# A change to a kernel

A Trainium2 kernel in Tile. Each change is traced through the code before it is run; then its result is given, and at the end why.

## The inputs

From the reference program:

~~~python
D_MODEL = 2048
BATCH = 1
SEQ = 256
DEPTH = 2
N_MIXERS = 4
HEAD_DIM = 128
N_SB_HEADS = D_MODEL // HEAD_DIM
N_FOX_HEADS = D_MODEL // HEAD_DIM
SWA_HEAD_DIM = 64
N_SWA_HEADS = D_MODEL // SWA_HEAD_DIM
N_SWA_KV_HEADS = N_SWA_HEADS // 8
WINDOW = 128
MLA_HEADS = D_MODEL // 128
Q_LORA = D_MODEL // 4
KV_LORA = D_MODEL // 8
QK_NOPE = 128
QK_ROPE = 64
V_HEAD = 128
ROPE_THETA = 10000.0
MEM_LEN = 256
MEM_HEADS = 4
MEM_HEAD_DIM = 128
D_FF = ((8 * D_MODEL // 3 + 255) // 256) * 256
CONV_WIDTH = 3
NUM_BUCKETS = 32
MAX_DISTANCE = 128
Q_BLOCK = 128
EPS = 1e-6
SB_W = N_SB_HEADS * HEAD_DIM
FOX_W = N_FOX_HEADS * HEAD_DIM
SWA_W = N_SWA_HEADS * SWA_HEAD_DIM
SWA_KV_W = N_SWA_KV_HEADS * SWA_HEAD_DIM
MLA_W = MLA_HEADS * V_HEAD
MEM_W = MEM_HEADS * MEM_HEAD_DIM
kernel_name = 'hybrid_interleaved_sb_fox_swa_mla'
~~~

The reference program's inputs, by name, type and shape:

~~~text
x: float32 [1, 256, 2048]
mem: float32 [1, 256, 2048]
positions: int32 [1, 256]
rel_bias: float32 [32, 32]
attn_norm: float32 [2, 2048]
mem_norm: float32 [2, 2048]
w_mem_kv: float32 [2, 2048, 1024]
ffn_norm: float32 [2, 2048]
ffn_w_up: float32 [2, 2048, 11264]
ffn_conv_w: float32 [2, 3, 11264]
ffn_conv_b: float32 [2, 11264]
ffn_w_down: float32 [2, 5632, 2048]
final_norm: float32 [2048]
sb_w_in: float32 [1, 2048, 6656]
sb_w_out: float32 [1, 2560, 2048]
fox_w_in: float32 [1, 2048, 6672]
fox_b_f: float32 [1, 16]
fox_w_out: float32 [1, 2560, 2048]
swa_w_in: float32 [0, 2048, 3072]
swa_sinks: float32 [0, 32]
swa_w_out: float32 [0, 2560, 2048]
mla_w_in: float32 [0, 2048, 1344]
mla_q_norm: float32 [0, 512]
mla_w_uq: float32 [0, 512, 3072]
mla_kv_norm: float32 [0, 256]
mla_w_ukv: float32 [0, 256, 4096]
mla_w_out: float32 [0, 2560, 2048]
~~~

## The kernel

This version passes the check below.

~~~python
from contextlib import ExitStack
import concourse.bass as bass
import concourse.tile as tile
from concourse import mybir
from concourse._compat import with_exitstack
F32 = mybir.dt.float32
F32R = mybir.dt.float32r
BF16 = mybir.dt.bfloat16
AF = mybir.ActivationFunctionType
ALU = mybir.AluOpType
AX = mybir.AxisListType
P = 128
T = 256
HD = 128
MH = 4
EPS = 1e-6
SCALE = HD ** -0.5
NEG = -1e30
CW = 1024
SPARE = 7
AHEAD = 2
RAW = 7
def thirds(nf):
    a = (nf + 2) // 3
    b = (nf - a + 1) // 2
    return [a, b, nf - a - b]
class Nothing:
    def __getattr__(self, name):
        return self
    def __call__(self, *args, **kwargs):
        return self
    def __getitem__(self, key):
        return self
class Ordered:
    def __init__(self, tc, engine):
        self.tc, self.engine, self.last = tc, engine, None
    def __getattr__(self, name):
        op = getattr(self.engine, name)
        def issue(*args, **kwargs):
            r = op(*args, **kwargs)
            if self.last is not None:
                self.tc.add_manual_dep(r.ins, self.last,
                                       mybir.DependencyInfo(mybir.DependencyClass.NoSync,
                                                            mybir.DependencyReason.DATA), reason="order")
            self.last = r.ins.name
            return r
        return issue
class Late:
    def __init__(self, trunk, items, lo, hi):
        self.trunk, self.items, self.lo, self.hi = trunk, items, lo, hi
    def __len__(self):
        return self.hi - self.lo
    def __iter__(self):
        for i in range(self.lo, self.hi):
            self.trunk.need(self.items, i + 1)
            yield self.items[i]
class Trunk:
    def __init__(self, ctx, tc, a, out, chunks):
        self.a, self.out = a, out
        self.KT = a["xT"].shape[1]
        self.NH = a["wq0"].shape[0]
        self.NF = a["wg0"].shape[0]
        self.chunks, self.dry = (chunks, False) if chunks is not None else ([], True)
        if self.dry:
            no = Nothing()
            self.sp = self.act = self.dve = self.pool = self.pe = no
            self.cp = self.rawp = self.whp = self.wlp = self.slots = no
            self.pairp = self.vp = self.sm = self.rp = self.acc = self.zp = self.misc = no
        else:
            nc = tc.nc
            self.sp, self.act, self.dve, self.pool, self.pe = (
                Ordered(tc, e) for e in (nc.sync, nc.scalar, nc.vector, nc.gpsimd, nc.tensor))
            pool = lambda n, b, **k: ctx.enter_context(tc.tile_pool(name=n, bufs=b, **k))
            psum = dict(space=bass.MemoryType.PSUM)
            self.cp = pool("const", 1)
            self.rawp = pool("raw", RAW)
            self.whp = pool("wh", AHEAD + 1)
            self.wlp = pool("wl", AHEAD + 1)
            self.slots = pool("slots", MH + max(self.NH, self.KT) + SPARE)
            self.pairp = pool("pair", 3)
            self.vp = pool("v", 1)
            self.sm = pool("small", 2)
            self.rp = pool("rp", 2)
            self.acc = pool("acc", 4, **psum)
            self.zp = pool("zp", 1, **psum)
            self.misc = pool("misc", 2, **psum)
        self.n = 0
        self.bg = []
        self.chunk = self.loaded = self.copied = 0
        self.raws, self.ws, self.subs = {}, {}, []
    def nm(self, s):
        self.n += 1
        return f"{s}_{self.n}"
    def slot(self, dt=F32R, n=2 * T):
        return self.slots.tile([P, 2 * T], dt, tag="slot", name=self.nm("s"))[:, :n]
    def pair(self, dt=F32):
        return self.pairp.tile([P, 2, 384], dt, tag="pair", name=self.nm("p"))
    def small(self, tag, shape):
        return self.sm.tile(shape, F32, tag=tag, name=self.nm(tag))
    def acc_bank(self):
        return self.acc.tile([P, 2 * T], F32, tag="acc", name=self.nm("acc"))
    def misc_bank(self):
        return self.misc.tile([P, 2 * T], F32, tag="misc", name=self.nm("misc"))
    def pair_bank(self):
        return self.zp.tile([P, 2, 2 * T], F32, tag="zp", name=self.nm("zp"))
    def load(self, name, shape):
        t = self.cp.tile(shape, F32, tag=name, name=name)
        self.act.dma_start(t, self.a[name])
        return t
    def filled(self, name, value, n=P):
        t = self.cp.tile([P, n], F32, tag=name, name=name)
        self.pool.memset(t, value)
        return t
    def triangle(self, name, dt, op, inside, outside, cm, step, blocks=(0,)):
        n = (blocks[-1] + 1) * P
        t = self.slot(F32, n)
        self.pool.memset(t, inside)
        for b in blocks:
            d = t[:, b * P:(b + 1) * P]
            self.pool.affine_select(out=d, in_=d, compare_op=op, fill=outside, base=0, pattern=[[step, P]],
                                    channel_multiplier=cm)
        r = self.cp.tile([P, n], dt, tag=name, name=name)
        self.dve.tensor_copy(r, t)
        return r
    def consts(self):
        self.gains = self.load("gains", [P, 7, self.KT])
        self.mhalf = self.filled("mhalf", -0.5, 2)
        warm = self.small("ms", [P, 2])
        self.act.copy(warm, self.mhalf)
        self.ones = self.filled("ones", 1.0)
        self.ident = self.filled("ident", 0.0)
        self.pool.affine_select(out=self.ident, in_=self.ident, compare_op=ALU.not_equal, fill=1.0, base=0,
                                pattern=[[-1, P]], channel_multiplier=1)
    def late_consts(self):
        cp = self.cp
        self.cw = self.load("convw", [P, 2, 3, 2 * self.NF])
        self.cb = self.load("convb", [P, 2, 2 * self.NF])
        self.bf = self.load("bf", [P, P])
        self.identb = cp.tile([P, P], BF16, tag="identb", name="identb")
        self.dve.tensor_copy(self.identb, self.ident)
        self.negones = cp.tile([P, P], F32R, tag="negones", name="negones")
        self.dve.tensor_scalar(out=self.negones, in0=self.ones, scalar1=-1.0, scalar2=None, op0=ALU.mult)
        yield
        self.negL = self.triangle("negL", F32R, ALU.is_ge, -1.0, 0.0, 1, -1)
        yield
        self.mstrict = self.triangle("mstrict", BF16, ALU.is_gt, 0.0, NEG, -1, 1, (0, 2))
        yield
        self.mcausal = self.triangle("mcausal", BF16, ALU.is_ge, 0.0, NEG, 1, -1, (0, 1))
        yield
        self.U = self.triangle("U", F32, ALU.is_ge, 1.0, 0.0, -1, 1)
        self.fsum = cp.tile([P, P], F32, tag="fsum", name="fsum")
        self.pool.memset(self.fsum, 0.0)
        for r in (0, 32, 64):
            for i in range(2):
                d = self.fsum[:, r:r + self.NH]
                self.pool.affine_select(out=d, in_=d, compare_op=ALU.not_equal, fill=1.0, base=-i * self.NH,
                                        pattern=[[-1, self.NH]], channel_multiplier=1)
        self.sel = cp.tile([P, self.NH], BF16, tag="sel", name="sel")
        self.pool.memset(self.sel, 0.0)
        for b in (0, 32, 64):
            self.pool.affine_select(out=self.sel, in_=self.sel, compare_op=ALU.not_equal, fill=1.0,
                                    base=-b, pattern=[[-1, self.NH]], channel_multiplier=1)
    def spawn(self, gen, delay=-1):
        self.bg.append([0, gen])
        if delay < 0:
            self.step(self.bg[-1])
        else:
            self.bg[-1][0] = delay
    def step(self, job):
        try:
            job[0] += next(job[1]) or 0
        except StopIteration:
            self.bg.remove(job)
    def tick(self):
        for job in list(self.bg):
            if job[0] > 0:
                job[0] -= 1
            else:
                self.step(job)
        for sub in self.subs:
            sub()
        self.subs = []
    def need(self, res, n):
        while len(res) < n:
            self.tick()
    def drain(self):
        while self.bg:
            self.tick()
    def load_chunk(self, i, pieces=1):
        src = self.chunks[i]
        n = src.shape[-1]
        raw = self.rawp.tile([P, CW], F32, tag="raw", name=self.nm("raw"))[:, :n]
        for j in range(pieces):
            s = slice(j * n // pieces, (j + 1) * n // pieces)
            self.sp.dma_start(raw[:, s], src[:, s])
        self.raws[i] = raw
    def split_chunk(self, i, pieces=1):
        raw = self.raws.pop(i)
        n = raw.shape[-1]
        wh = self.whp.tile([P, CW], F32R, tag="wh", name=self.nm("wh"))[:, :n]
        wl = self.wlp.tile([P, CW], F32R, tag="wl", name=self.nm("wl"))[:, :n]
        def low(s=slice(0, n)):
            self.dve.tensor_tensor(out=wl[:, s], in0=raw[:, s], in1=wh[:, s].bitcast(F32), op=ALU.subtract)
        if pieces == 1:
            self.act.copy(wh, raw)
            self.subs.append(low)
        for j in range(pieces if pieces > 1 else 0):
            s = slice(j * n // pieces, (j + 1) * n // pieces)
            self.act.copy(wh[:, s], raw[:, s])
            low(s)
        self.ws[i] = (wh, wl)
    def stream(self, src):
        if self.dry:
            self.chunks.append(src)
            return Nothing(), Nothing()
        i = self.chunk
        self.chunk += 1
        last = len(self.chunks)
        last_load = min(i + AHEAD + RAW, self.loaded + 2, last)
        while self.loaded < last_load:
            self.load_chunk(self.loaded)
            self.loaded += 1
        while self.copied < min(i + AHEAD + 1, last):
            self.split_chunk(self.copied)
            self.copied += 1
        return self.ws.pop(i)
    def mm(self, out, l, r, start=False, stop=False):
        self.pe.matmul(out, l, r, start=start, stop=stop, skip_group_check=True)
    def mm3(self, out, lh, ll, rh, rl, start, stop):
        self.mm(out, lh, rh, start, False)
        self.mm(out, lh, rl, False, False)
        self.mm(out, ll, rh, False, stop)
    def colmm(self, ps, w, c0, acts, start, stop):
        wh, wl = w
        for i, x in enumerate(acts):
            s = slice((c0 + i) * P, (c0 + i + 1) * P)
            last = stop and i == len(acts) - 1
            self.mm(ps, wh[:, s], x, start and i == 0, last)
            self.mm(ps[:, :T], wl[:, s], x[:, :T], False, last)
            if i % 4 == 3 or i == len(acts) - 1:
                self.tick()
    def col_job(self, src, acts):
        per = CW // P
        for c in range(0, len(acts), per):
            part = acts[c:c + per]
            w = self.stream(src[:, c * P:(c + len(part)) * P])
            if c == 0:
                ps = self.acc_bank()
            self.colmm(ps, w, 0, part, c == 0, c + per >= len(acts))
        return ps
    def row_job(self, src, acts, before=None):
        nch = src.shape[0]
        for c in range(nch):
            wh, wl = self.stream(src[c])
            if before:
                before(c + 2)
            if c == 0:
                pss = [self.acc_bank() for _ in range(2)]
            for i in range(2):
                x = acts[2 * c + i]
                s = slice(i * 512, (i + 1) * 512)
                for b in range(2):
                    self.mm3(pss[b], x[:, b * P:(b + 1) * P], x[:, T + b * P:T + (b + 1) * P],
                             wh[:, s], wl[:, s], c == i == 0, c == nch - 1 and i == 1)
                self.tick()
        return pss
    def high(self, dst, src):
        self.act.copy(dst, src)
    def low(self, dst, src, high):
        self.dve.tensor_tensor(out=dst, in0=src, in1=high.bitcast(F32), op=ALU.subtract)
    def gain_high(self, dst, x, g):
        self.act.activation(dst[:, :T], x, AF.Copy, scale=g)
    def gain_low(self, dst, x, g):
        self.dve.scalar_tensor_tensor(out=dst[:, T:], in0=x, scalar=g, in1=dst[:, :T].bitcast(F32),
                                      op0=ALU.mult, op1=ALU.subtract)
    def new_ssq(self):
        return [self.rp.tile([P, T], F32, tag="ssq", name=self.nm("ssq"), bufs=1)]
    def square(self, ssq, x, k, pool=False):
        sq = ssq[0] if k == 0 else self.slot(F32, T)
        if pool:
            self.pool.tensor_tensor(out=sq, in0=x, in1=x, op=ALU.mult)
        else:
            self.act.activation(sq, x, AF.Square)
        return sq
    def add_square(self, ssq, sq, k, pool=False, keep=False):
        last = k == self.KT - 1
        if k > 0 and not (keep and last):
            (self.pool if pool else self.dve).tensor_tensor(out=ssq[0], in0=ssq[0], in1=sq, op=ALU.add)
        if last:
            ssq.append(sq if keep else None)
    def rnorm(self, ssq, res, scaled=False):
        while len(ssq) < 2:
            yield
        if ssq[1] is None:
            yield 1
        ps = self.misc_bank()
        parts = [sq for sq in ssq if sq is not None]
        for i, sq in enumerate(parts):
            for b in range(2):
                self.mm(ps[:, b:b + 1], sq[:, b * P:(b + 1) * P], self.ones[:, 0:1], i == b == 0, i == len(parts) - 1)
        yield
        ms = self.small("ms", [P, 2])
        self.dve.tensor_scalar(out=ms, in0=ps[:, 0:2], scalar1=1.0 / (self.KT * P), scalar2=EPS,
                               op0=ALU.mult, op1=ALU.add)
        rcol = self.small("rcol", [P, 2])
        self.pool.tensor_tensor(out=rcol, in0=ms, in1=self.mhalf, op=ALU.pow)
        yield
        self.rB_ps = ps = self.misc_bank()
        for b in range(2):
            self.mm(ps[:, b * P:(b + 1) * P], rcol[:, b:b + 1].to_broadcast([P, P]), self.ident, b == 0, True)
        yield
        rB = self.rp.tile([P, T], F32, tag="rB", name=self.nm("rB"))
        self.act.copy(rB, ps[:, :T])
        got = [rcol, rB]
        if scaled:
            rBs = self.rp.tile([P, T], F32, tag="rBs", name=self.nm("rBs"), bufs=1)
            self.dve.tensor_scalar(out=rBs, in0=rB, scalar1=SCALE, scalar2=None, op0=ALU.mult)
            got.append(rBs)
        res.extend(got)
    def halves(self, ps, rB):
        t = self.slot(F32, T)
        self.act.copy(t, ps[:, T:])
        self.dve.tensor_tensor(out=t, in0=ps[:, :T], in1=t, op=ALU.add)
        self.dve.tensor_tensor(out=t, in0=t, in1=rB, op=ALU.mult)
        return t
    def scaled_split(self, dst, ps, res, i):
        while len(res) <= i:
            yield
        t = self.halves(ps, res[i])
        yield
        self.high(dst[:, :T], t)
        yield
        self.low(dst[:, T:], t, dst[:, :T])
    def row_split(self, dst, pss, res):
        while not res:
            yield
        rcol = res[0]
        for b in range(2):
            s = rcol[:, b:b + 1]
            self.act.activation(dst[:, b, 0], pss[b], AF.Copy, scale=s)
            yield
            self.dve.scalar_tensor_tensor(out=dst[:, b, 1], in0=pss[b], scalar=s, in1=dst[:, b, 0].bitcast(F32),
                                          op0=ALU.mult, op1=ALU.subtract)
    def tri_values(self, v, hs, a_h, a_l, os_):
        ps = self.misc_bank()
        for i in range(2):
            q = ps[:, i * T:(i + 1) * T]
            h, l = a_h[:, i], a_l[:, i]
            self.mm3(q, v[:, 0, 0, hs[i]], v[:, 0, 1, hs[i]], h[:, :T], l[:, :T], i == 0, True)
            self.mm3(q[:, P:], v[:, 1, 0, hs[i]], v[:, 1, 1, hs[i]], h[:, T:], l[:, T:], False, True)
        yield from self.outputs(ps, os_)
    def outputs(self, ps, os_):
        yield
        for i, o in enumerate(os_):
            self.high(o[:, :T], ps[:, i * T:(i + 1) * T])
        yield
        for i, o in enumerate(os_):
            self.low(o[:, T:], ps[:, i * T:(i + 1) * T], o[:, :T])
    def sb_pair(self, qs, ks, v, hs, os_):
        z = self.pair_bank()
        for i in range(2):
            q, k = qs[i], ks[i]
            self.mm3(z[:, i, :T], k[:, :P], k[:, T:T + P], q[:, :T], q[:, T:], True, True)
            self.mm3(z[:, i, T:384], k[:, P:T], k[:, T + P:], q[:, P:T], q[:, T + P:], False, True)
        zz = z[:, :, :384]
        yield
        sp = self.pair()
        self.act.activation(sp, zz, AF.Abs)
        yield
        self.act.activation(sp, sp, AF.Exp, scale=-1.0)
        yield
        self.act.activation(sp, sp, AF.Ln, bias=1.0)
        yield
        self.dve.scalar_tensor_tensor(out=sp, in0=zz, scalar=0.0, in1=sp, op0=ALU.max, op1=ALU.add)
        yield
        for b in (0, 2):
            d = sp[:, :, b * P:(b + 1) * P]
            self.pool.affine_select(out=d, in_=d, compare_op=ALU.is_gt, fill=0.0, base=0,
                                    pattern=[[0, 2], [1, P]], channel_multiplier=-1)
        yield
        sh, sl = self.pair(F32R), self.pair(F32R)
        self.high(sh, sp)
        yield
        self.low(sl, sp, sh)
        yield 1
        for i in range(2):
            for s in (sh[:, i], sl[:, i]):
                self.mm(z[:, i, :384], self.negL, s, stop=True)
                self.mm(z[:, i, P:T], self.negones, s[:, T:], stop=True)
            self.mm(z[:, i, :384], self.identb, self.mstrict, stop=True)
        yield
        w = self.pair()
        self.act.activation(w, zz, AF.Exp)
        yield
        ah, al = self.pair(F32R), self.pair(F32R)
        self.high(ah, w)
        yield
        self.low(al, w, ah)
        yield
        yield from self.tri_values(v, hs, ah, al, os_)
    def softmax(self, s, w, parts):
        n = len(parts)
        nmx, den, rec = (self.small(t, [P, 4]) for t in ("nmx", "den", "rec"))
        for i, (h, c) in enumerate(parts):
            self.dve.tensor_reduce(out=nmx[:, i:i + 1], in_=s[:, h, c], axis=AX.X, op=ALU.max, negate=True)
        yield
        for i, (h, c) in enumerate(parts):
            self.act.activation(w[h][:, c], s[:, h, c], AF.Exp, bias=nmx[:, i:i + 1], accum_out=den[:, i:i + 1])
        yield
        self.dve.reciprocal(rec[:, :n], den[:, :n])
        for i, (h, c) in enumerate(parts):
            self.dve.tensor_scalar(out=w[h][:, c], in0=w[h][:, c], scalar1=rec[:, i:i + 1], scalar2=None,
                                   op0=ALU.mult)
        yield 1
    def fox_gates(self, xg, res):
        KT, NH = self.KT, self.NH
        n = KT * NH
        raw = self.slot(F32, n).rearrange("p (k h) -> p k h", h=NH)
        self.sp.dma_start(raw, self.a["wf"])
        while len(res) < 3:
            yield
        rcol = res[0]
        W = 2 * NH
        wfs = []
        for k in range(0, KT, 4):
            wf = self.slot()
            parts = wf.rearrange("p (k r a h) -> p k r a h", k=4, a=2, h=NH)
            src = raw[:, k:k + 4].unsqueeze(2).to_broadcast([P, 4, P // W, NH])
            self.high(parts[:, :, :, 0], src)
            yield
            self.low(parts[:, :, :, 1], src, parts[:, :, :, 0])
            wfs.append(wf)
        yield
        ps = self.misc_bank()
        for k in range(KT):
            self.mm(ps, wfs[k // 4][:, k % 4 * P:(k % 4 + 1) * P], xg[k], k == 0, k == KT - 1)
            if k % 4 == 3:
                yield
        fall = self.slot(F32)
        self.act.copy(fall, ps)
        yield
        ps = self.misc_bank()
        for b in range(2):
            for i in range(2):
                self.mm(ps[:, b * P:(b + 1) * P], fall[:, i * T + b * P:i * T + (b + 1) * P], self.fsum,
                        b == i == 0, i == 1)
        yield
        f, e, low = (self.slot(F32, T).rearrange("p (b r) -> p b r", b=2) for _ in range(3))
        for b in range(2):
            self.dve.scalar_tensor_tensor(out=f[:, b], in0=ps[:, b * P:(b + 1) * P], scalar=rcol[:, b:b + 1],
                                          in1=self.bf, op0=ALU.mult, op1=ALU.add)
        yield
        self.act.activation(e, f, AF.Abs)
        self.act.activation(e, e, AF.Exp, scale=-1.0)
        yield
        self.act.activation(e, e, AF.Ln, bias=1.0)
        self.dve.scalar_tensor_tensor(out=low, in0=f, scalar=0.0, in1=f, op0=ALU.max, op1=ALU.subtract)
        yield
        self.dve.tensor_tensor(out=e, in0=e, in1=low, op=ALU.add)
        yield
        ps = self.misc_bank()
        self.mm(ps[:, :P], e[:, 0], self.U, True, True)
        self.mm(ps[:, P:T], e[:, 0], self.ones, False, False)
        self.mm(ps[:, P:T], e[:, 1], self.U, False, True)
        yield
        c, rest = self.slot(F32, T), self.slot(F32, T)
        self.act.copy(c, ps[:, :T])
        yield
        hi, mid = self.slot(BF16, T), self.slot(BF16, T)
        c3 = self.cp.tile([P, 384], BF16, tag="c3", name="c3")
        self.dve.tensor_copy(hi, c)
        self.dve.tensor_tensor(out=rest, in0=c, in1=hi, op=ALU.subtract)
        self.dve.tensor_copy(mid, rest)
        yield
        self.dve.tensor_tensor(out=c3[:, :T], in0=rest, in1=mid, op=ALU.subtract)
        self.dve.tensor_copy(c3[0:32, :T], hi[0:32])
        self.dve.tensor_copy(c3[32:64, :T], mid[32:64])
        self.dve.tensor_copy(c3[:, T:], c3[:, :P])
        n3 = self.cp.tile([P, T], BF16, tag="n3", name="n3")
        self.dve.tensor_scalar(out=n3, in0=c3[:, :T], scalar1=-1.0, scalar2=None, op0=ALU.mult)
        self.gates = [c3, n3]
    def fox_pair(self, qs, ks, v, hs, os_, h0):
        while not self.gates:
            yield
        c3, n3 = self.gates
        s = self.pair_bank()
        q0, q1, d = slice(0, P), slice(P, T), slice(T, 384)
        for i in range(2):
            q, k, z = qs[i], ks[i], s[:, i]
            sel = self.sel[:, h0 + i:h0 + i + 1]
            self.mm3(z[:, :T], q[:, q1], q[:, T + P:], k[:, :T], k[:, T:], True, True)
            self.mm3(z[:, d], q[:, q0], q[:, T:T + P], k[:, q0], k[:, T:T + P], False, True)
            self.mm(z[:, :T], n3[:, q1], sel.to_broadcast([P, T]), stop=True)
            self.mm(z[:, d], n3[:, q0], sel.to_broadcast([P, P]), stop=True)
            self.mm(z[:, :384], sel.to_broadcast([P, P]), c3, stop=True)
            self.mm(z[:, P:384], self.identb, self.mcausal, stop=True)
        yield
        w = self.pair()
        yield from self.softmax(s, [w[:, i] for i in range(2)],
                                [(i, c) for i in range(2) for c in (slice(0, T), d)])
        pt = self.pair_bank()
        for i in range(2):
            for dst, src in ((0, 2), (1, 0), (2, 1)):
                self.pe.transpose(pt[:, i, dst * P:(dst + 1) * P], w[:, i, src * P:(src + 1) * P], self.ident)
        yield
        ph, pl = self.pair(F32R), self.pair(F32R)
        self.high(ph, pt[:, :, :384])
        yield
        self.low(pl, pt[:, :, :384], ph)
        yield
        yield from self.tri_values(v, hs, ph, pl, os_)
    def mem_pair(self, qs, h0, os_):
        s = self.pair_bank()
        for i in range(2):
            q, k = qs[i], self.memk[h0 + i]
            for b in range(2):
                self.mm3(s[:, i, b * T:(b + 1) * T], q[:, b * P:(b + 1) * P], q[:, T + b * P:T + (b + 1) * P],
                         k[:, :T], k[:, T:], b == 0, True)
        yield
        w = [self.slot(F32) for _ in range(2)]
        yield from self.softmax(s, w, [(i, slice(b * T, (b + 1) * T)) for i in range(2) for b in range(2)])
        pt = self.pair_bank()
        for i in range(2):
            for m in range(2):
                for b in range(2):
                    self.pe.transpose(pt[:, i, m * T + b * P:m * T + (b + 1) * P],
                                      w[i][:, b * T + m * P:b * T + (m + 1) * P], self.ident)
        yield
        ph, pl = [self.slot() for _ in range(2)], [self.slot() for _ in range(2)]
        for i in range(2):
            self.high(ph[i], pt[:, i])
        yield
        for i in range(2):
            self.low(pl[i], pt[:, i], ph[i])
        yield
        ps = self.misc_bank()
        for i in range(2):
            hs = slice((h0 + i) * HD, (h0 + i + 1) * HD)
            for m in range(2):
                mt = slice(m * T, (m + 1) * T)
                self.mm3(ps[:, i * T:(i + 1) * T], self.memv[:, m, 0, hs], self.memv[:, m, 1, hs],
                         ph[i][:, mt], pl[i][:, mt], i == m == 0, m == 1)
        yield from self.outputs(ps, os_)
    def mem_load(self, l, xm):
        KT = self.KT
        ssq = self.new_ssq() if l == 0 else None
        raws = {}
        for k in range(0, KT + 4, 2):
            if k < KT:
                raws[k] = self.slot(F32)
                self.sp.dma_start(raws[k], self.a["memT"][:, k:k + 2, :].rearrange("p a t -> p (a t)"))
            if k < 4:
                yield 2
                continue
            for j in range(2):
                m = k - 4 + j
                src = raws[k - 4][:, j * T:(j + 1) * T]
                g = self.gains[:, 2 + l, m:m + 1]
                t = self.slot()
                self.gain_high(t, src, g)
                if l == 0:
                    self.add_square(ssq, self.square(ssq, src, m, True), m, True)
                yield
                self.gain_low(t, src, g)
                xm.append(t)
            if l == 0:
                yield
        if l == 0:
            res = []
            yield 6
            yield from self.rnorm(ssq, res)
            self.mrcol = self.cp.tile([P, 2], F32, tag="mrcol", name="mrcol")
            self.mrB = self.cp.tile([P, T], F32, tag="mrB", name="mrB")
            yield
            self.dve.tensor_copy(self.mrcol, res[0])
            self.dve.tensor_copy(self.mrB, res[1])
            self.mres.extend([self.mrcol, self.mrB])
    def mem_kv(self, l, xm):
        a = self.a
        self.need(xm, self.KT)
        self.memk = []
        for h in range(MH):
            ps = self.col_job(a[f"wmk{l}"][h], xm)
            t = self.cp.tile([P, 2 * T], F32R, tag=f"memk{h}", name=self.nm("memk"))
            self.spawn(self.scaled_split(t, ps, self.mres, 1))
            self.memk.append(t)
        pss = self.row_job(a[f"wmv{l}"], xm)
        self.memv = self.cp.tile([P, 2, 2, 512], F32R, tag="memv", name=self.nm("memv"))
        self.spawn(self.row_split(self.memv, pss, self.mres))
    def mixer(self, l, ssq, before=None):
        a, xg = self.a, self.xg
        os_, om, xm, res = [], [], [], []
        self.spawn(self.rnorm(ssq, res, True), 15 if before else 2)
        self.spawn(self.mem_load(l, xm), 12 if before else 3)
        if l == 1:
            self.spawn(self.fox_gates(xg, res), 0)
        for g in range(self.NH // 4):
            pss = self.row_job(a[f"wv{l}"][g], xg, before if g == 0 else None)
            if before and g == 0:
                self.spawn(self.late_consts())
            v = self.vp.tile([P, 2, 2, 512], F32R, tag="v", name=self.nm("v"))
            self.spawn(self.row_split(v, pss, res))
            for p in range(2):
                qs, ks, hs, oo = [], [], [], []
                for i in range(2):
                    h = 4 * g + 2 * p + i
                    for name, dst, r in (("wq", qs, 2), ("wk", ks, 1)):
                        ps = self.col_job(a[f"{name}{l}"][h], xg)
                        dst.append(self.slot())
                        self.spawn(self.scaled_split(dst[-1], ps, res, r))
                    hs.append(slice((2 * p + i) * HD, (2 * p + i + 1) * HD))
                    oo.append(self.slot())
                os_.extend(oo)
                if l == 0:
                    self.spawn(self.sb_pair(qs, ks, v, hs, oo), 2)
                else:
                    self.spawn(self.fox_pair(qs, ks, v, hs, oo, 4 * g + 2 * p), 2)
            if g == 0:
                self.mem_kv(l, xm)
        for p in range(MH // 2):
            qs, oo = [], []
            for i in range(2):
                ps = self.col_job(a[f"wqm{l}"][2 * p + i], xg)
                qs.append(self.slot())
                self.spawn(self.scaled_split(qs[-1], ps, res, 2))
                oo.append(self.slot())
            om.extend(oo)
            self.spawn(self.mem_pair(qs, 2 * p, oo), 2 if p else 3)
        return os_, om
    def project(self, parts, done):
        for n0 in range(0, self.KT, 4):
            pss = []
            for i, (src, per, acts) in enumerate(parts):
                last = i == len(parts) - 1
                for j in range(0, 4, per):
                    w = self.stream(src(n0 + j))
                    for m in range(per):
                        if i == 0:
                            pss.append(self.acc_bank())
                        self.colmm(pss[j + m], w, m * len(acts), acts, i == 0, last)
                        if last:
                            self.spawn(self.add_to_x(n0 + j + m, pss[j + m], done))
    def add_to_x(self, n, ps, done):
        x = self.x[:, n]
        for half in (ps[:, T:], ps[:, :T]):
            self.dve.tensor_tensor(out=x, in0=half, in1=x, op=ALU.add)
        if done:
            yield
            yield from done(n)
    def next_norm(self, g):
        ssq = self.new_ssq()
        def done(n):
            x, gain = self.x[:, n], self.gains[:, g, n:n + 1]
            self.gain_high(self.xg[n], x, gain)
            sq = self.square(ssq, x, n)
            yield
            self.gain_low(self.xg[n], x, gain)
            self.add_square(ssq, sq, n)
        return ssq, done
    def final_norm(self):
        ssq = self.new_ssq()
        def done(n):
            x = self.x[:, n]
            sq = self.square(ssq, x, n)
            self.act.activation(x, x, AF.Copy, scale=self.gains[:, 6, n:n + 1])
            if n < self.KT - 1:
                yield
            self.add_square(ssq, sq, n, keep=True)
        return ssq, done
    def conv(self, ps, rn, l, j):
        while len(rn) < 2:
            yield
        u = self.halves(ps, rn[1])
        yield
        w = lambda t: self.cw[:, l, t, j:j + 1]
        c = self.slot(F32, T)
        self.act.activation(c, u, AF.Identity, scale=w(2), bias=self.cb[:, l, j:j + 1])
        yield
        for d in (1, 2):
            self.dve.scalar_tensor_tensor(out=c[:, d:], in0=u[:, :T - d], scalar=w(2 - d), in1=c[:, d:],
                                          op0=ALU.mult, op1=ALU.add)
        yield
        return c
    def gate(self, ps, rn, l, j, out):
        s = yield from self.conv(ps, rn, l, j)
        self.act.activation(s, s, AF.Silu)
        out.append(s)
    def value(self, ps, rn, l, j, gate, hid):
        c = yield from self.conv(ps, rn, l, self.NF + j)
        while not gate:
            yield
        self.dve.tensor_tensor(out=c, in0=c, in1=gate[0], op=ALU.mult)
        yield
        h = self.slot()
        self.high(h[:, :T], c)
        yield
        self.low(h[:, T:], c, h[:, :T])
        hid.append(h)
    def ffn(self, l, ssq):
        a = self.a
        rn, hid = [], []
        self.spawn(self.rnorm(ssq, rn), 2)
        lo = up = 0
        for t, n in enumerate(thirds(self.NF)):
            while up < min(lo + n + 2, self.NF):
                g = []
                self.spawn(self.gate(self.col_job(a[f"wg{l}"][up], self.xg), rn, l, up, g))
                self.spawn(self.value(self.col_job(a[f"wu{l}"][up], self.xg), rn, l, up, g, hid))
                up += 1
            c = min((n + 1) // 2, CW // P)
            src = a[f"wd{l}{t}"]
            done = None
            if t == 2:
                ssq, done = self.next_norm(1) if l == 0 else self.final_norm()
            first, rest = Late(self, hid, lo, lo + c), Late(self, hid, lo + c, lo + n)
            self.project([(lambda m: src[m][:, :c * P], 1, first), (lambda m: src[m][:, c * P:], 1, rest)],
                         done)
            lo += n
        return ssq
    def start(self):
        KT = self.KT
        ssq = self.new_ssq()
        def fetch(p):
            if 2 * p < KT:
                self.sp.dma_start(self.x[:, 2 * p:2 * p + 2], self.a["xT"][:, 2 * p:2 * p + 2])
        def prepare(p):
            for k in (2 * p, 2 * p + 1) if 2 * p < KT else ():
                x, g = self.x[:, k], self.gains[:, 0, k:k + 1]
                self.gain_high(self.xg[k], x, g)
                self.gain_low(self.xg[k], x, g)
                self.add_square(ssq, self.square(ssq, x, k, k < 4 or k % 2 == 1), k, True)
        if not self.dry:
            for c in range(5):
                fetch(c)
                self.load_chunk(c, 2 if c == 0 else 1)
            for p in range(5, KT // 2):
                fetch(p)
        for c in range(2):
            prepare(c)
            if not self.dry:
                self.split_chunk(c, 2)
        self.loaded, self.copied = 5, 2
        return ssq, prepare
    def run(self):
        KT = self.KT
        self.x = self.cp.tile([P, KT, T], F32, tag="x", name="x")
        xg = self.cp.tile([P, KT, 2 * T], F32R, tag="xg", name="xg")
        self.xg = [xg[:, k] for k in range(KT)]
        self.gates, self.mres = [], []
        self.consts()
        ssq, before = self.start()
        half = min(8, self.NH)
        for l in range(2):
            os_, om = self.mixer(l, ssq, before if l == 0 else None)
            ssq, done = self.next_norm(4 + l)
            wo, wom = self.a[f"wo{l}"], self.a[f"wom{l}"]
            parts = [(lambda n: wo[n][:, :half * P], 1, os_[:half])]
            if self.NH > half:
                parts.append((lambda n: wo[n][:, half * P:], 1, os_[half:]))
            parts.append((lambda n: wom[n // 2], 2, om))
            self.project(parts, done)
            ssq = self.ffn(l, ssq)
        res = []
        self.drain()
        self.spawn(self.rnorm(ssq, res))
        self.drain()
        rB = self.rB_ps[:, :T].unsqueeze(1)
        n = 0
        for w in (1, 2, 3, 3, 3, 2, 2):
            xs = self.x[:, n:n + w]
            self.dve.tensor_tensor(out=xs, in0=xs, in1=rB.to_broadcast([P, w, T]), op=ALU.mult)
            self.sp.dma_start(self.out[:, n:n + w], xs)
            n += w
@with_exitstack
def trunk_kernel(ctx, tc, arrays, out):
    order = Trunk(ctx, tc, arrays, out, None)
    order.run()
    Trunk(ctx, tc, arrays, out, order.chunks).run()
def pack(i):
    import numpy as np
    f = {k: np.asarray(v) for k, v in i.items()}
    D = f["x"].shape[-1]
    KT = D // P
    NH = D // HD
    FF = f["ffn_w_down"].shape[1]
    NF = FF // P
    MW = MH * HD
    def cols(w):
        K, N = w.shape
        return np.ascontiguousarray(w.reshape(K // P, P, N // P, P).transpose(2, 1, 0, 3)).reshape(N // P, P, K)
    def rows(w):
        K, N = w.shape
        t = w.reshape(K // (2 * P), 2, P, N // 512, 512).transpose(3, 0, 2, 1, 4)
        return np.ascontiguousarray(t).reshape(N // 512, K // (2 * P), P, 1024)
    def act(x):
        return np.ascontiguousarray(x[0].T.reshape(KT, P, T).transpose(1, 0, 2))
    def vec(g):
        return g.reshape(g.shape[:-1] + (-1, P))
    o = {"xT": act(f["x"]), "memT": act(f["mem"])}
    g = np.concatenate([f["attn_norm"], f["mem_norm"], f["ffn_norm"], f["final_norm"][None]])
    o["gains"] = np.ascontiguousarray(vec(g).transpose(2, 0, 1))
    o["convw"] = np.ascontiguousarray(vec(f["ffn_conv_w"]).transpose(3, 0, 1, 2))
    o["convb"] = np.ascontiguousarray(vec(f["ffn_conv_b"]).transpose(2, 0, 1))
    bf = np.zeros((P, P), np.float32)
    for r in (0, 32, 64):
        bf[:, r:r + NH] = f["fox_b_f"]
    o["bf"] = bf
    fox = f["fox_w_in"][0]
    o["wf"] = np.ascontiguousarray(fox[:, 3 * D:3 * D + NH].reshape(KT, P, NH).transpose(1, 0, 2))
    for l, (w, wo, qm) in enumerate(((f["sb_w_in"][0], f["sb_w_out"][0], 3 * D),
                                     (fox, f["fox_w_out"][0], 3 * D + NH))):
        o[f"wq{l}"] = cols(w[:, :D])
        o[f"wk{l}"] = cols(w[:, D:2 * D])
        o[f"wv{l}"] = rows(w[:, 2 * D:3 * D])
        o[f"wqm{l}"] = cols(w[:, qm:qm + MW])
        kv = f["w_mem_kv"][l]
        o[f"wmk{l}"] = cols(kv[:, :MW])
        o[f"wmv{l}"] = rows(kv[:, MW:])[0]
        o[f"wo{l}"] = cols(wo[:D])
        m = cols(wo[D:])
        o[f"wom{l}"] = np.ascontiguousarray(m.reshape(KT // 2, 2, P, MW).transpose(0, 2, 1, 3)).reshape(KT // 2, P, 2 * MW)
        up = f["ffn_w_up"][l]
        o[f"wg{l}"] = cols(up[:, :FF])
        o[f"wu{l}"] = cols(up[:, FF:])
        lo = 0
        for t, n in enumerate(thirds(NF)):
            o[f"wd{l}{t}"] = cols(f["ffn_w_down"][l][lo * P:(lo + n) * P])
            lo += n
    return o
def kernel(**inputs):
    import numpy as np
    import concourse.bacc as bacc
    from concourse.bass_utils import run_bass_kernel_spmd
    arrays = pack(inputs)
    nc = bacc.Bacc("TRN2", target_bir_lowering=False, num_devices=1)
    aps = {k: nc.dram_tensor(f"in_{k}", v.shape, mybir.dt.from_np(v.dtype), kind="ExternalInput").ap()
           for k, v in arrays.items()}
    shape = arrays["xT"].shape
    out = nc.dram_tensor("out_y", shape, F32, kind="ExternalOutput").ap()
    with tile.TileContext(nc) as tc:
        trunk_kernel(tc, aps, out)
    r = run_bass_kernel_spmd(nc, [{f"in_{k}": v for k, v in arrays.items()}], core_ids=[0])
    y = r.results[0]["out_y"]
    KT = shape[1]
    return np.ascontiguousarray(y.transpose(1, 0, 2).reshape(KT * P, T).T)[None]
~~~

## The check

Each version is built for the chip and then run in the instruction-level simulator with its race detector on. The run must end, and the outputs must be finite and agree with the reference within bounds. A version can fail by a data race, a semaphore race, a deadlock, NaN or inf, wrong values, a read of memory that it has not written, or a refusal by the build. The simulator fills memory that was never written with NaN and refuses most reads of bytes that still belong to an earlier tile. Tile gives a tile its slot at its first write; tiles of one tag take their slots in the order in which the code first writes them, while other ready work may be reordered; a deadlock over slots is found when the kernel is built. The race detector takes semaphore waits and drains, with what follows from them, as order. Queue order serves between TensorE's matmuls and transposes, except in the row-tile case below; on another engine it does not order a compute instruction's write after an earlier compute instruction's read, whatever the distance. It also counts as data races, when nothing orders them, two engines on one PSUM bank and 32-partition quadrant, reads included; two matmuls from different row tiles of one tiling mode into one bank and quadrant; and two Pool instructions in which different Q7 cores both read or both write the same 16 partitions, the cores being counted from each operand's start partition. A wait on an engine's compute instruction covers its earlier compute instructions. Most reads of SBUF or PSUM bytes last written under another tensor's name are refused, padding included.

## Change 1, to the kernel above

~~~diff
--- before.py
+++ after.py
@@ -230,6 +230,10 @@
         self.mm(out, lh, rh, start, False)
         self.mm(out, lh, rl, False, False)
         self.mm(out, ll, rh, False, stop)
+    def two_mm3(self, a, b, start):
+        for n, (i, j) in enumerate(((1, 3), (1, 4), (2, 3))):
+            for m, p in enumerate((a, b)):
+                self.mm(p[0], p[i], p[j], start and n == m == 0, n == 2)
     def colmm(self, ps, w, c0, acts, start, stop):
         wh, wl = w
         for i, x in enumerate(acts):
@@ -292,7 +296,7 @@
         while len(ssq) < 2:
             yield
         if ssq[1] is None:
-            yield 1
+            yield 2
         ps = self.misc_bank()
         parts = [sq for sq in ssq if sq is not None]
         for i, sq in enumerate(parts):
@@ -346,8 +350,8 @@
         for i in range(2):
             q = ps[:, i * T:(i + 1) * T]
             h, l = a_h[:, i], a_l[:, i]
-            self.mm3(q, v[:, 0, 0, hs[i]], v[:, 0, 1, hs[i]], h[:, :T], l[:, :T], i == 0, True)
-            self.mm3(q[:, P:], v[:, 1, 0, hs[i]], v[:, 1, 1, hs[i]], h[:, T:], l[:, T:], False, True)
+            self.two_mm3((q, v[:, 0, 0, hs[i]], v[:, 0, 1, hs[i]], h[:, :T], l[:, :T]),
+                         (q[:, P:], v[:, 1, 0, hs[i]], v[:, 1, 1, hs[i]], h[:, T:], l[:, T:]), i == 0)
         yield from self.outputs(ps, os_)
     def outputs(self, ps, os_):
         yield
@@ -360,8 +364,8 @@
         z = self.pair_bank()
         for i in range(2):
             q, k = qs[i], ks[i]
-            self.mm3(z[:, i, :T], k[:, :P], k[:, T:T + P], q[:, :T], q[:, T:], True, True)
-            self.mm3(z[:, i, T:384], k[:, P:T], k[:, T + P:], q[:, P:T], q[:, T + P:], False, True)
+            self.two_mm3((z[:, i, :T], k[:, :P], k[:, T:T + P], q[:, :T], q[:, T:]),
+                         (z[:, i, T:384], k[:, P:T], k[:, T + P:], q[:, P:T], q[:, T + P:]), True)
         zz = z[:, :, :384]
         yield
         sp = self.pair()
@@ -488,8 +492,8 @@
         for i in range(2):
             q, k, z = qs[i], ks[i], s[:, i]
             sel = self.sel[:, h0 + i:h0 + i + 1]
-            self.mm3(z[:, :T], q[:, q1], q[:, T + P:], k[:, :T], k[:, T:], True, True)
-            self.mm3(z[:, d], q[:, q0], q[:, T:T + P], k[:, q0], k[:, T:T + P], False, True)
+            self.two_mm3((z[:, :T], q[:, q1], q[:, T + P:], k[:, :T], k[:, T:]),
+                         (z[:, d], q[:, q0], q[:, T:T + P], k[:, q0], k[:, T:T + P]), True)
             self.mm(z[:, :T], n3[:, q1], sel.to_broadcast([P, T]), stop=True)
             self.mm(z[:, d], n3[:, q0], sel.to_broadcast([P, P]), stop=True)
             self.mm(z[:, :384], sel.to_broadcast([P, P]), c3, stop=True)
@@ -625,7 +629,7 @@
                 self.spawn(self.scaled_split(qs[-1], ps, res, 2))
                 oo.append(self.slot())
             om.extend(oo)
-            self.spawn(self.mem_pair(qs, 2 * p, oo), 2 if p else 3)
+            self.spawn(self.mem_pair(qs, 2 * p, oo), 2 if p else 4)
         return os_, om
     def project(self, parts, done):
         for n0 in range(0, self.KT, 4):
~~~

### Trace

1. Hunks in order:
   - `two_mm3` is added: six matmuls alternating between two tuples (out, lh, ll, rh, rl).
   - `rnorm`: `yield 1` becomes `yield 2`. It moves the statistics matmuls, `ms`, `rcol`, `rB` and the misc banks one tick.
   - `tri_values`: two `mm3` calls are interleaved in one misc bank.
   - `sb_pair`: likewise, in `z[:, i]`, one zp bank per i.
   - `fox_pair`: likewise, in `s[:, i]`.
   - `mixer`: the first `mem_pair` gets delay 4 instead of 3. It moves zp, slot and misc uses.

2. Operand indices. `mm3` issues lh·rh, lh·rl, ll·rh. In the tuple, 1 is lh, 2 is ll, 3 is rh and 4 is rl, so (1,3), (1,4), (2,3) are the same products. Argument order matches `mm(out, l, r, start, stop)`. Operands, dtypes and shapes are those of the removed calls.

3. Start flags in `sb_pair` and `fox_pair`. Does b's first matmul meet stale bits? `start and n == m == 0` is true only for a's first matmul. By the Trainium skill's PSUM page that clears the whole 2 KiB bank's bits in the written quadrants. b then writes columns 256 to 383 with clear bits and overwrites; its next two add. a's next two add to columns 0 to 255, bits set. i=1 lies in the other bank with its own start. Later negL, sel and mask matmuls find all 384 columns set. Closed.

4. `tri_values` overlaps: a covers q[0:256], b covers q[128:256]. For i=0, a's first clears and writes; b's first finds bits set in 128..255 and adds, as intended. The rest add. For i=1, start is False; columns 256..511 are still clear from i=0, so a's first overwrites and b adds onto it. Only the sum order differs. The matmuls stay in order on TensorE through `Ordered`, and all contract 128 rows. Closed.

5. `rnorm`, layer 0. Tag ssq has `bufs=1`. Can the mem ssq be written in the code before the main ssq is read?
   - `row_job` has 8 chunks with 2 ticks each, ticks 1 to 16. Prepare(7) runs at c=5, so `ssq` has length 2 after tick 10.
   - rnorm, delay 15, steps at tick 16 and yields 2. Ticks 17 and 18 count down; tick 19 issues the matmuls reading ssq (18 before).
   - mem_load, delay 12, steps at 13 (k=0, yield 2), at 16 (k=2, yield 2), and at 19 (k=4): `self.square(ssq, src, m, True)` writes the mem ssq.
   Both land on tick 19. `for job in list(self.bg)` follows spawn order, and rnorm is spawned first, so the read is written first. The Pool write waits on a TensorE read whose own inputs are earlier Pool adds. No cycle; the margin is now list order alone, but it is deterministic.

6. Accumulator banks there, 4 slots. rcol is at tick 20, rB_ps at 21, `res` at 22. `row_split` reads pss[0] at 22 and 23, pss[1] at 23 and 24. The first wq job takes ticks 17 to 20 (third bank), wk takes 21 to 24 (fourth), and the fifth bank is first written after tick 24. Every reader of pss[0] is already in the code. Closed.

7. Mem statistics, layer 0. k=4..18 take three ticks each, 19 to 42. Tick 43 yields 6, tick 50 yields 2, then matmuls at 53, rcol 54, rB_ps 55, rB 56, `mres` 57. Group 0 ends at tick 48; wmk jobs end at 52, 56, 60, 64. Banks for heads 0 to 2 are held at most; head 0 is released from 57, before head 3 starts. The misc bank of the first sb_pair is read at 49 and 50, that of the second is written at 64, so no third live misc bank arises at 53 or 55. Closed.

8. Layer 1 mixer. rnorm delay 2: step at 3, matmuls at 6, `res` at 9. fox_gates builds wf at 9 to 13, matmuls 14 to 17, `fall` 18, later misc banks at 19 and 24, gates at 27. The first fox_pair starts at 35. Slots about tick 26: 16 xm, 1 raw, c, rest, hi, mid, q0, k0, one temporary, 24 of 27. Closed.

9. FFN. `rn` is filled at tick 9; col jobs end at 4, 8, 12, 16, so the fifth bank after 16 follows the first bank's readers at 9. Final rnorm has `ssq[1]` set and skips the yield. Its rB_ps read is unchanged.

10. First `mem_pair`, with M its spawn tick. The last sb_pair was spawned at M-8: z at M-5, masking matmuls at M+4, last z reader (`Exp` into w) at M+5. The mem s is now written at M+5, later in the list than that reader. The last fox_pair has its pt low at M+2. This side is looser than before.

11. The other side: zp has one slot. First pair: s M+5, nmx M+6, exp M+7, scale M+8, countdown M+9, transposes M+10, high M+11, low M+12. Second pair: spawned M+8, delay 2, s at M+11. So s is now written in the code before `self.low(pl[i], pt[:, i], ph[i])`; previously that low fell at M+11, ahead of it. Is there a cycle?
   - TensorE stops at s until pt is released, which needs the low on VectorE at M+12.
   - The low needs the transposes (M+10) and ph (ScalarE, M+11), both ahead of s.
   - VectorE work between: the `subs` low of the chunk split at `stream` after M+10. Its wl slot (3 buffers) is that of the previous chunk, whose matmuls end before M+10, ahead of s. Its raw and wh copy are issued earlier too.
   - Between s and the low the code issues only the second half of that wo chunk's matmuls; none feeds the low.
   So the low can run, pt is released, and s follows with a wait.

12. Slots for pl at M+12: 16 os_, 2 qs of the second pair (held by the blocked s), 2 ph, 2 pl make 22 of 27. w was released by the transposes, the second pair's w is first written at M+13, and om comes later. pl need not wait on anything behind s. Closed.

13. om in `project`: outputs of the first pair at M+14 and M+15, of the second at M+20 and M+21. wo halves use ticks M+9 to M+24, so wom reads om after them. os_[8:] is read after M+16; the last pair's outputs finished by M+10. Misc banks at M+13 and M+19 have their readers in between. No unwritten read.

14. Weighing: bits and sums hold. The two tight places are the ssq tie at tick 19, closed by list order, and the second s overtaking the pt low, closed because nothing that low needs sits behind s on TensorE. The latter is the riskiest access, and `self.low(pl[i], pt[:, i], ph[i])` closes it through its earlier inputs. The forecast is a pass.

Verdict before the run: it passes the check (chance of passing: 88 in 100).

### Result

The version passed the check.

## Why change 1 passed

A near version deadlocked:

~~~text
DeadlockException: Deadlock detected!
Tile zp_680_3823 (needed by I-3824, InstMatmult from kernel.py::40) is waiting for a slot of tag 'zp' of pool 'zp' (bufs=1); all of that tag's slots are held by zp_679_3814.
Tile wh_691_3862 (needed by I-3864, InstTensorCopy from kernel.py::40) is waiting for a slot of tag 'wh' of pool 'wh' (bufs=3); all of that tag's slots are held by wh_659_3712, wh_672_3768, wh_676_3802.
Tile raw_695_3907 (needed by I-3908, InstDMACopy from kernel.py::40) is waiting for a slot of tag 'raw' of pool 'raw' (bufs=7); all of that tag's slots are held by raw_638_3600, raw_644_3629, raw_650_3667, raw_658_3710, raw_671_3766, raw_675_3800, raw_690_3860.
[cut]
~~~

From that version to this one (the hunks that bear on the fault; 4 others are left out):

~~~diff
--- before.py
+++ after.py
@@ -626,5 +630,5 @@
                 oo.append(self.slot())
             om.extend(oo)
-            self.spawn(self.mem_pair(qs, 2 * p, oo), 2 if p else 5)
+            self.spawn(self.mem_pair(qs, 2 * p, oo), 2 if p else 4)
         return os_, om
     def project(self, parts, done):
~~~

The tight place is the one zp slot, shared by the first `mem_pair`'s pt and the second pair's s. Each engine issues in code order through `Ordered`, so pt's last reader must be issued before anything on VectorE that waits for s.

With M as the first pair's spawn, the second pair writes s at M+11 and issues its `tensor_reduce` at M+12. With delay 4 (`2 if p else 4`), `self.low(pl[i], pt[:, i], ph[i])` also falls at M+12. `for job in list(self.bg)` steps the first pair first, so this low precedes the reduce, pt is released and s follows.

With delay 5, the transposes and s share M+11, the reduce is issued at M+12 and the low at M+13. The low waits behind the reduce, the reduce waits for s, and s waits for pt. The message fits: eight transposes separate zp_679_3814 from zp_680_3823, s is I-3824, and nine names (ph, pl, w, nmx, den, rec) precede raw_690. The wh and raw waits are likely consequences, since the held chunks' matmuls queue behind s. The message names the slots; the VectorE link comes from the code. `two_mm3` did not cure this.

On a chip. No chip run of this version is shown, and a pass in the simulator leaves that open.

The trace in hindsight. The forecast was right, and step 11 decided it. It picked the right slot and reader, but never placed the second pair's `tensor_reduce`, issued in the same tick M+12 just after the low; list order there is the whole margin.

Step 11 is false in "Between s and the low the code issues only the second half of that wo chunk's matmuls": `tick` runs `subs` after the jobs, so the chunk's wl subtraction is issued at the end of M+11, after s. It needs nothing behind s, so the conclusion stands.

The recounted ticks in steps 5 to 10, 12 and 13 hold. The pass settles the ssq tie at tick 19 and the slot count for this build.

To carry over. When a delay moves one of two coroutines sharing a one-slot PSUM tag, check that the old tile's last reader is issued before the new tile's first reader on that same engine, including list order within a shared tick.
